# A change to a kernel

A Trainium2 kernel in raw Bass. Each change is traced through the code before it is run; then its result is given, and at the end why.

## The inputs

From the reference program:

~~~python
D_MODEL = 1024
BATCH = 1
SEQ = 256
DEPTH = 2
GRID_W = 64
CTX_LEN = 256
N_BRANCH = 3
BRANCH_W = 512
ML_HEADS = 8
ML_DH = 64
ML_W = ML_HEADS * ML_DH
ML_QK_W = 2 * ML_W
CONV_K = 5
MLA_HEADS = 8
Q_LORA = 384
KV_LORA = 256
NOPE_D = 64
ROPE_D = 32
QK_D = NOPE_D + ROPE_D
MLA_DV = 64
RET_HEADS = 8
RET_DK = 32
RET_DV = 64
RET_W = RET_HEADS * RET_DV
N_EXPERTS = 16
EXPERT_FF = 1024
CAP_FACTOR = 2
CHUNK = 128
QBLK = 128
ROPE_BASE = 10000.0
EPS = 1e-6
PROJ_WIDTHS = (ML_QK_W, ML_W, ML_W, 4 * ML_HEADS, Q_LORA, KV_LORA, ROPE_D,
               RET_HEADS * RET_DK, RET_HEADS * RET_DK, RET_W, RET_W, N_BRANCH * D_MODEL)
N_IN = sum(PROJ_WIDTHS)
kernel_name = 'hybrid_mlstm_mla_retention_ecmoe_dit'
_drawn_inputs = setup_inputs
def setup_inputs(seed: int = 0) -> dict:
    key = jax.random.key(seed)
    ks = jax.random.split(key, 32)
    f32 = jnp.float32
    nrm = lambda k, shape: jax.random.normal(k, shape, f32)
    w = lambda k, shape, fan_in, s=1.0: nrm(k, shape) * (s * fan_in ** -0.5)
    gain = lambda k, shape: 1.0 + 0.02 * nrm(k, shape)
    bias = lambda k, shape: 0.02 * nrm(k, shape)
    D = D_MODEL
    b_in = bias(ks[9], (DEPTH, N_IN))
    goff = ML_QK_W + 2 * ML_W
    fb = jnp.linspace(3.0, 6.0, ML_HEADS, dtype=f32) + bias(ks[10], (DEPTH, 2, ML_HEADS))
    b_in = b_in.at[:, goff + ML_HEADS:goff + 2 * ML_HEADS].set(fb[:, 0])
    b_in = b_in.at[:, goff + 3 * ML_HEADS:goff + 4 * ML_HEADS].set(fb[:, 1])
    return {
        'x': nrm(ks[0], (BATCH, SEQ, D)),
        'c': nrm(ks[1], (BATCH, D)),
        'ctx': nrm(ks[2], (BATCH, CTX_LEN, D)),
        'c_ctx': nrm(ks[3], (D,)),
        'ada_w': w(ks[4], (DEPTH, D, 6 * D), D, 0.5),
        'ada_b': bias(ks[5], (DEPTH, 6 * D)),
        'norm1_w': gain(ks[6], (DEPTH, D)),
        'norm2_w': gain(ks[7], (DEPTH, D)),
        'w_in': w(ks[8], (DEPTH, D, N_IN), D),
        'b_in': b_in,
        'conv_w': w(ks[11], (DEPTH, CONV_K, ML_QK_W), CONV_K),
        'conv_b': bias(ks[12], (DEPTH, ML_QK_W)),
        'ml_norm_w': gain(ks[13], (DEPTH, ML_W)),
        'mla_qa_norm': gain(ks[14], (DEPTH, Q_LORA)),
        'mla_wq_b': w(ks[15], (DEPTH, Q_LORA, MLA_HEADS * QK_D), Q_LORA),
        'mla_kva_norm': gain(ks[16], (DEPTH, KV_LORA)),
        'mla_wkv_b': w(ks[17], (DEPTH, KV_LORA, MLA_HEADS * (NOPE_D + MLA_DV)), KV_LORA),
        'q_norm_w': gain(ks[18], (DEPTH, QK_D)),
        'k_norm_w': gain(ks[19], (DEPTH, QK_D)),
        'ret_norm_w': gain(ks[20], (DEPTH, RET_W)),
        'w_branch': w(ks[21], (DEPTH, N_BRANCH, BRANCH_W, D), BRANCH_W),
        'w_out': w(ks[22], (DEPTH, D, D), D),
        'router_w': w(ks[23], (DEPTH, D, N_EXPERTS), D),
        'exp_w1': w(ks[24], (DEPTH, N_EXPERTS, D, EXPERT_FF), D),
        'exp_w3': w(ks[25], (DEPTH, N_EXPERTS, D, EXPERT_FF), D),
        'exp_w2': w(ks[26], (DEPTH, N_EXPERTS, EXPERT_FF, D), EXPERT_FF),
    }
def setup_inputs(seed=0):
    import zlib
    import numpy as np
    out = dict(_drawn_inputs(seed))
    spreads = {}
    factors = {'norm1_w': 6.828,
     'norm2_w': 5.903,
     'conv_b': 64.0,
     'ml_norm_w': 33.172,
     'mla_qa_norm': 8.0,
     'mla_kva_norm': 8.0,
     'q_norm_w': 8.0,
     'k_norm_w': 8.0,
     'ret_norm_w': 8.0}
    for name, (base, spread) in spreads.items():
        noise = np.random.default_rng([zlib.crc32(name.encode()), seed]).standard_normal(out[name].shape)
        drawn = base * np.exp(spread * noise) if base else spread * noise
        out[name] = __import__('jax').numpy.asarray(drawn.astype(out[name].dtype))
    for name, factor in factors.items():
        out[name] = (out[name] * factor).astype(out[name].dtype)
    return out
~~~

## The kernel

This version passes the check below. Parts that the changes do not touch are left out, as marked.

~~~python
import concourse.bass as bass
from concourse import mybir
from contextlib import ExitStack
F32 = mybir.dt.float32
BF16 = mybir.dt.bfloat16
ALU = mybir.AluOpType
ACT = mybir.ActivationFunctionType
AX = mybir.AxisListType
P = 128
D = 1024
KD = D // P
CT, LT = 256, 256
T = CT + LT
NT = T // P
DEPTH = 2
H = 8
W = 512
DH = 64
Q_LORA, KV_LORA, NOPE, ROPE, QK = 384, 256, 64, 32, 96
RK = 32
E, FF, CAP = 16, 1024, 32
EPS = 1e-6
# ... lines 23 to 28 stand in the diff
VB_N = 53
class Signal:
    def __init__(self, sem):
        self.sem, self.base, self.total = sem, 0, 0
    def inc(self, n=1):
        self.total += n
        return self.sem, n
    def reach(self, n):
        return self.sem, self.base + n
# ... lines 38 to 49 left out
        tiles = range(s, NT)
    else:
        tiles = {0: (0, 2, 3), 1: (0, 1, 2, 3), 2: (2,), 3: (2, 3)}[s]
    return [t for t in tiles if not last or t >= 2]
def build_program(nc, a, out):
    ctx = ExitStack()
    with ctx:
        def sb(name, shape, dt=F32):
            return ctx.enter_context(nc.sbuf_tensor(name, shape, dt))
        ring = sb("ring", [P, SLOTS, SLOT])
        xT = sb("xT", [P, KD, T])
        hT = sb("hT", [P, KD, T])
# ... lines 62 to 65 left out
        rope = sb("rope", [P, 2, 2, ROPE])
# ... lines 67 to 73 left out
        bank = [ctx.enter_context(nc.psum_tensor(f"bank{i}", [P, 512], F32)) for i in range(8)]
        ident, ones = consts[:, 0:P], consts[:, P:2 * P]
# ... lines 76 to 89 left out
        S = Signals(("pe", "act", "dve", "pool", "weights_used", "small_loaded", "stored", "rows_ready",
            "w_ready", "p_ready", "pv_done", "scores_ready", "num_read", "dve_step", "act_step",
            "even_table", "odd_table", "sel_ready", "gathered", "selT_done", "w13_done", "silu_done",
            "hid_ready", "hidT_done", "hidT_ready", "ys_ready", "scattered", "x_added",
            "xs_ready", "selT_ready", "max_ready", "exp_ready", "pT_done", "pT_ready", "gate_pe", "gate_act",
            "gate_dve", "masked_ready", "norm_pe", "norm_act", "norm_dve",
            "x_loaded", "mod_rows_ready", "mod_turned", "mod_added", "vectors_turned"))
        slot_loaded = [ctx.enter_context(nc.semaphore(f"slot_loaded{i}")) for i in range(SLOTS)]
        def link(eng, sig, ins):
            ins.then_inc(*sig.inc())
            eng.wait_ge(*sig.latest())
        def stage():
            for s in S.all:
                s.base = s.total
            return nc.Block(no_gpsimd_drain=True)
        def region(at, *shape):
# ... lines 106 to 113 left out
            if len(shape) == 4:
                return v.rearrange("p (a b c d) -> p a b c d", a=shape[0], b=shape[1], c=shape[2])
# ... lines 116 to 124 stand in the diff
            ada = k_major(a["ada_w"][l])
            add(("ada", l, r), [ada[:, :, j * 512:(j + 1) * 512] for j in range(4 * r, 4 * r + 4)])
# ... lines 127 to 134 stand in the diff
            if l == 0:
                add_modulation(0, 1)
            add_w_in("o", C_O, 512)
            if l == 0:
                add_modulation(0, 2)
# ... lines 140 to 156 stand in the diff
                w1, w3, w2 = (k_major(a[x][l, e]) for x in ("exp_w1", "exp_w3", "exp_w2"))
# ... lines 158 to 176 stand in the diff
                self.rows_a, self.rows_b = work[0:VA_N, at:at + P], work[0:VB_N, at + P:at + 2 * P]
            def load(self, pool):
                l = self.l
                def rows(dst, at, src):
                    pool.dma_start(dst[at:at + src.shape[0], :], src).then_inc(*S.small_loaded.inc(16))
# ... lines 182 to 194 left out
            def turn(self, pe, b):
                nc.tensor.transpose(b[:, 0:VA_N], self.rows_a, ident[0:VA_N, 0:VA_N])
                nc.tensor.transpose(b[:, P:P + VB_N], self.rows_b, ident[0:VB_N, 0:VB_N]) \
                    .then_inc(*S.vectors_turned.inc())
            def store(self, dve, b):
                dve.wait_ge(*S.vectors_turned.reach(1))
                nc.vector.tensor_copy(vA[:, self.l, :], b[:, 0:VA_N])
                link(dve, S.dve_step, nc.vector.tensor_copy(vB[:, self.l, :], b[:, P:P + VB_N]))
# ... lines 203 to 219 left out
            def copy_rows(self, act):
                if self.i:
                    act.wait_ge(*S.mod_turned.reach(self.i))
                act.wait_ge(S.weights_used.sem, self.n0 + 4)
                nc.scalar.copy(self.rows, self.a[:, :]).then_inc(*S.mod_rows_ready.inc())
            def turn(self, pe):
                pe.wait_ge(*S.mod_rows_ready.reach(self.i + 1))
                if self.i:
                    pe.wait_ge(*S.mod_added.reach(self.i))
                for i in range(4):
                    ins = nc.tensor.transpose(self.b[:, i * P:(i + 1) * P], self.rows[:, i * P:(i + 1) * P], ident)
                ins.then_inc(*S.mod_turned.inc())
# ... lines 232 to 250 left out
        with stage() as block:
            vectors = Vectors(0, 4608)
            shifts = Modulation(0, 0, 0, 5120, bank[4], bank[5])
            @block.sync
            def _(sp):
                for dst, src in (
                        (consts[:, :], a["consts"]),
                        (cond_rows[0:KD, :], a["c_ctx"].rearrange("(k p) -> k p", p=P)),
                        (cond_rows[KD:2 * KD, :], a["c"].rearrange("b (k p) -> (b k) p", p=P)),
# ... lines 260 to 268 stand in the diff
                nc.gpsimd.memset(eps[:, :], EPS).then_inc(*S.pool.inc())
                vectors.load(pool)
                for dst, src in ((mask_in, a["masks"]), (rope[:, :, :, :], a["rope"]), (slot_no[:, :], a["slot_no"])):
                    pool.dma_start(dst, src).then_inc(*S.small_loaded.inc(16))
# ... lines 273 to 290 left out
            def _(act):
                act.wait_ge(*S.pool.reach(2))
                act.wait_ge(*S.pe.reach(1))
                nc.scalar.activation(condT[:, :, 0:2], bank[7][:, 0:2 * KD].rearrange("p (s k) -> p k s", s=2),
                                     ACT.Silu).then_inc(*S.act.inc())
                shifts.copy_rows(act)
# ... lines 297 to 326 left out
                def _(pe):
                    for k in range(KD):
                        pe.wait_ge(*S.act.reach(k + 1))
                        ins = nc.tensor.matmul(bank[0][:, q0:], ones, square[:, k, q0:], start=(k == 0),
                                               stop=(k == KD - 1))
                    ins.then_inc(*S.pe.inc())
# ... lines 333 to 343 left out
        def token_major(pe, jobs, banks, g=0):
# ... lines 345 to 358 left out
        YA, YB, YC = 12544, 12544 + 2048, 12544 + 4096
        yT = region(YA, 12, T)
        def add_bias(dve, banks, jobs, bias, g=0, jobs_before=0, after={}):
# ... lines 362 to 376 left out
        def load_bias(pool, l, dst, col, n):
            pool.dma_start(dst, a["b_in"][l, col:col + n].partition_broadcast(P)) \
                .then_inc(*S.small_loaded.inc(16))
# ... lines 380 to 391 left out
        def project_a(l, last):
            q_tiles = [2, 3] if last else [0, 1, 2, 3]
            n_g, n_qk, n_o, n_v = (first[key, l] for key in ("g", "qk", "o", "v"))
# ... lines 395 to 397 left out
            rounds = [] if l else [Modulation(0, 1, 0, YC, bank[2], bank[3]), Modulation(0, 2, 1, YC, bank[2], bank[3])]
# ... lines 399 to 402 left out
            g4 = g_pre.rearrange("p t (g h) -> p t g h", g=4)
# ... lines 404 to 410 stand in the diff
                    nc.gpsimd.memset(region(9408, 512), 0.0).then_inc(*S.pool.inc())
                    nc.gpsimd.memset(pad[:, :, :, :], 0.0).then_inc(*S.pool.inc())
                    nc.gpsimd.memset(v_aug[:, :, :, DH:DH + 1], 1.0).then_inc(*S.pool.inc())
                    nc.gpsimd.memset(stack[:, :, :], 0.0).then_inc(*S.pool.inc())
                @block.tensor
                def _(pe):
                    def running_sums():
                        pe.wait_ge(*S.gate_dve.reach(2))
                        for d in range(2):
                            rows = slice(32 * d, 32 * d + 32)
                            for t in range(NT):
                                cols = slice(t * P, (t + 1) * P)
# ... lines 423 to 730 left out
            def turn(self, pe):
                pe.wait_ge(*S.norm_dve.reach(3))
                for i in range(self.nq):
                    for f in range(4):
                        ins = nc.tensor.transpose(bank[4 + i][:, f * P:(f + 1) * P],
                                                  self.flat[:, self.t0 + i, f * P:(f + 1) * P], ident)
                    ins.then_inc(*S.norm_pe.inc())
            def store(self, dve):
                for i in range(self.nq):
                    dve.wait_ge(*S.norm_pe.reach(i + 1))
                    t = self.t0 + i
                    nc.vector.tensor_tensor(yT[:, self.y_out:self.y_out + 4, t * P:(t + 1) * P],
                                            bank[4 + i][:, :].rearrange("p (f t) -> p f t", f=4),
                                            vB[:, self.l, VB[self.vec]:VB[self.vec] + 4].unsqueeze(2).broadcast_to([P, 4, P]),
                                            ALU.mult).then_inc(*S.norm_dve.inc())
# ... lines 746 to 751 left out
        def project_b(l, last):
            q_tiles = [2, 3] if last else [0, 1, 2, 3]
            n0 = first["b", l]
# ... lines 755 to 760 left out
            norm = HeadNorm(l, last, h_sum, o_gate, region(0, NT, W), 0, "mln")
# ... lines 762 to 768 stand in the diff
                    nc.gpsimd.memset(sums, 1.0).then_inc(*S.pool.inc())
                @block.tensor
                def _(pe):
# ... lines 772 to 774 left out
                    pe.wait_ge(*S.norm_dve.reach(3 + len(q_tiles)))
                    for i, (src, width, t, _) in enumerate(lows):
                        pe.wait_ge(*S.p_ready.reach(i + 1))
# ... lines 778 to 828 left out
        def mla_heads(l, last):
            q_tiles = [2, 3] if last else [0, 1, 2, 3]
            n0 = first["bh", l]
# ... lines 832 to 837 left out
            jobs = [("q", t) for t in q_tiles] + [("k", t) for t in range(NT)]
# ... lines 839 to 845 stand in the diff
                        pool.dma_start(norm_w[:, i, :], a[x][l].partition_broadcast(P)) \
                            .then_inc(*S.small_loaded.inc(16))
                @block.tensor
                def _(pe):
                    def product(i):
# ... lines 851 to 857 left out
                        src, w, ks, cols = (qlT, wq, 3, 384) if kind == "q" else (kvT, wkv, 2, 512)
# ... lines 859 to 892 left out
                def _(dve):
                    dve.wait_ge(*S.small_loaded.reach(32))
                    for i, (kind, t) in enumerate(jobs):
# ... lines 896 to 924 left out
                        else:
                            link(dve, S.dve_step, nc.vector.tensor_tensor(sq, sq, w, ALU.mult))
                            nc.vector.tensor_copy(x[:, :, 0:NOPE], sq[:, :, 0:NOPE])
# ... lines 928 to 945 stand in the diff
                            pe.wait_ge(*S.exp_ready.reach(i - 1))
                        nc.tensor.matmul(bank[i % 2][:, 0:keys(t)], qT[0:QK, h, t * P:(t + 1) * P],
                                         kT[0:QK, h, 0:keys(t)], start=True, stop=True).then_inc(*S.scores_ready.inc())
                    def values(i):
                        t, h = jobs[i]
                        pe.wait_ge(*S.pT_ready.reach(i + 1))
# ... lines 952 to 957 left out
                        ins.then_inc(*S.pv_done.inc())
                    score(0)
# ... lines 960 to 965 stand in the diff
                        for s in range(keys(t) // P):
                            ins = nc.tensor.transpose(bank[2 + i % 2][:, s * P:(s + 1) * P],
                                                      probs[:, i % 2, s * P:(s + 1) * P], ident)
# ... lines 969 to 980 stand in the diff
                        t, h = jobs[i]
                        dve.wait_ge(*S.pv_done.reach(i + 1))
# ... lines 983 to 988 stand in the diff
                            sums_out(i - 2)
                        link(dve, S.dve_step, nc.vector.reduce_max(st[:, i % 2, 0:1], bank[i % 2][:, 0:keys(t)],
                                                                   axis=AX.X))
# ... lines 992 to 1010 stand in the diff
                        act.wait_ge(*S.max_ready.reach(i + 1))
                        if i >= 2:
                            act.wait_ge(*S.pT_done.reach(i - 1))
# ... lines 1014 to 1092 stand in the diff
            table_loaded = (S.even_table, S.odd_table)
            with stage() as block:
                @block.gpsimd
                def _(pool):
                    for h in range(H):
                        if h >= 2:
                            pool.wait_ge(*S.p_ready.reach(NT * (h - 1)))
                        pool.dma_start(decay[:, h % 2], a["decay"][h]).then_inc(*table_loaded[h % 2].inc(16))
                @block.tensor
                def _(pe):
                    def scores(h):
                        at = RK * (h % 4)
# ... lines 1105 to 1129 left out
                def _(dve):
                    for h in range(H):
# ... lines 1132 to 1134 left out
                        for s in range(NT):
                            if h:
                                dve.wait_ge(*S.pv_done.reach(NT * (h - 1) + s + 1))
# ... lines 1138 to 1143 left out
                            else:
                                o, x = ret_ring[:, s, CT:], bank[b + 2][:, (s - 2) * CT:(s - 1) * CT]
                                tab = decay[:, h % 2, 0, off:off + CT]
# ... lines 1147 to 1152 stand in the diff
                                       bank[6 + h % 2][:, t0 * DH:NT * DH].rearrange("p (t d) -> p t d", d=DH)) \
                            .then_inc(*S.num_read.inc())
        def merge_branches(l, last):
# ... lines 1156 to 1172 stand in the diff
                            arrived(pe, at + 1)
# ... lines 1174 to 1184 left out
                        if d < 3:
                            ins.then_inc(*S.pv_done.inc())
                        else:
# ... lines 1188 to 1193 stand in the diff
                            arrived(pe, m0 + d // 4)
# ... lines 1195 to 1200 left out
                        if d % 4 < 3:
                            ins.then_inc(*S.pT_done.inc())
                        else:
                            ins.then_inc(*S.weights_used.inc())
                @block.scalar
                def _(act):
                    norm.square(act)
# ... lines 1208 to 1213 stand in the diff
                            act.wait_ge(*S.dve.reach(i - 1))
                        nc.scalar.activation(sig[:, i % 2, lo:], bank[i % 2][:, lo:], ACT.Sigmoid,
                                             bias=vA[:, l, f:f + 1]).then_inc(*S.act.inc())
                @block.vector
                def _(dve):
                    norm.centre(dve)
# ... lines 1220 to 1231 stand in the diff
                        else:
                            link(dve, S.dve_step, nc.vector.tensor_tensor(tmp[:, i % 2, lo:], sig[:, i % 2, lo:],
                                                                          bank[2 + i % 2][:, lo:], ALU.mult))
                            nc.vector.tensor_tensor(m, m, tmp[:, i % 2, lo:], ALU.add).then_inc(*S.dve.inc())
                    for d in range(KD):
                        if d % 4 < 3:
                            dve.wait_ge(*S.pT_done.reach(d - d // 4 + 1))
                        else:
                            dve.wait_ge(S.weights_used.sem, m0 + d // 4 + 1)
# ... lines 1241 to 1258 left out
        def route(l, last):
# ... lines 1260 to 1274 left out
            with stage() as block:
                @block.gpsimd
                def _(pool):
                    pool.dma_start(router, a["router_w"][l].rearrange("(k p) e -> p k e", p=P)) \
                        .then_inc(*S.small_loaded.inc(16))
                    nc.gpsimd.memset(one_row, 1.0).then_inc(*S.pool.inc())
                    nc.gpsimd.memset(select[:, :, :, :], 0.0).then_inc(*S.pool.inc())
                    nc.gpsimd.memset(weight[:, :, :], 0.0).then_inc(*S.pool.inc())
# ... lines 1283 to 1333 left out
                def _(dve):
# ... lines 1335 to 1370 left out
                    for i in range(0, len(gathers), 2):
                        src, dst = gathered_out(i)
                        dve.wait_ge(*S.gathered.reach(i + 1))
                        nc.vector.tensor_copy(dst, src).then_inc(*S.x_added.inc())
        def experts(l, last):
            tiles = [2, 3] if last else [0, 1, 2, 3]
            t0, s0 = tiles[0], tiles[0] // 2
            ns, nt, lo = 2 - s0, len(tiles), t0 * P
            M = CAP * ns
            n0 = first["moe", l]
            def weights_at(j, k4, cols):
                return slot_view(n0 + j, k4, cols)
# ... lines 1383 to 1388 stand in the diff
                            src = a[("exp_w1", "exp_w3", "exp_w1", "exp_w3", "exp_w2", "exp_w2")[j]][l]
                            k4 = (0, 0, 1, 1, 0, 1)[j]
# ... lines 1391 to 1399 stand in the diff
                        for half in range(2):
                            for s in range(s0, 2):
                                at = 64 * half + CAP * (s - s0)
# ... lines 1403 to 1423 left out
                def _(pe):
# ... lines 1425 to 1438 left out
                    with pe.Fori(0, E // 2) as i:
                        for b in range(2):
                            e = 2 * i + b
                            pe.wait_ge(S.sel_ready.sem, S.sel_ready.base + e + 1)
# ... lines 1443 to 1449 stand in the diff
                                        st, en = kh == 0 and k == 0, kh == 1 and k == 3
# ... lines 1451 to 1457 left out
                                ins.then_inc(S.weights_used.sem, 2)
# ... lines 1459 to 1463 left out
                            for k in range(KD):
                                ins = nc.tensor.transpose(bank[4][:, k * 64:k * 64 + M], hid[0:M, k * P:(k + 1) * P],
                                                          ident[0:M, 0:M])
                            ins.then_inc(S.hidT_done.sem, 1)
# ... lines 1468 to 1474 stand in the diff
                                        ins = nc.tensor.matmul(bank[5][64 * c:64 * c + M, :], hidT[:, b, 4 * kh + k, 0:M],
                                                               w2[:, k, c * 512:(c + 1) * 512],
                                                               start=(kh == 0 and k == 0), stop=(kh == 1 and k == 3))
                                ins.then_inc(S.weights_used.sem, 1)
# ... lines 1479 to 1542 left out
        def store_latents():
            rows = region(0, 2, D)
            with stage() as block:
                @block.tensor
                def _(pe):
                    for i in range(4):
                        for j in range(4):
                            ins = nc.tensor.transpose(bank[i][:, j * P:(j + 1) * P],
                                                      xT[:, 4 * (i % 2) + j, CT + (i // 2) * P:CT + (i // 2 + 1) * P], ident)
                        ins.then_inc(*S.pe.inc())
                @block.vector
                def _(dve):
                    for i in range(4):
                        dve.wait_ge(*S.pe.reach(i + 1))
                        nc.vector.tensor_copy(rows[:, i // 2, (i % 2) * 512:(i % 2 + 1) * 512], bank[i][:, :]) \
                            .then_inc(*S.dve.inc())
                @block.sync
                def _(sp):
                    dst = out.rearrange("b (t p) d -> p (b t) d", p=P)
                    for t in range(2):
                        sp.wait_ge(*S.dve.reach(2 * t + 2))
                        sp.dma_start(dst[:, t, :], rows[:, t, :]).then_inc(*S.stored.inc(16))
                    sp.wait_ge(*S.stored.reach(32))
        for l in range(DEPTH):
# ... lines 1567 to 1569 left out
            project_a(l, last)
# ... lines 1571 to 1578 stand in the diff
# ... lines 1579 to 1584 left out
def shape_constants(np):
    i = np.arange(P)
    f32 = np.float32
    before = (i[:, None] <= i[None, :]).astype(f32)
    after = (i[:, None] >= i[None, :]).astype(f32)
# ... lines 1590 to 1596 left out
    rope = np.stack([np.concatenate([cos[0], cos[0], cos[1], cos[1]], 1),
                     np.concatenate([-sin[0], sin[0], -sin[1], sin[1]], 1)], 1)
    rope = rope.reshape(2, P, 2, ROPE).transpose(1, 0, 2, 3)
    g = np.log1p(-np.exp2(-5.0 - np.arange(H)))
    dt = (np.arange(3 * P)[None, :] - P - i[:, None]).astype(np.float64)
    decay = np.zeros((H, P, 2, 3 * P))
# ... lines 1603 to 1627 left out
~~~

## The check

Each version is built for the chip and then run in the instruction-level simulator with its race detector on. The run must end, and the outputs must be finite and agree with the reference within bounds. A version can fail by a data race, a semaphore race, a deadlock, NaN or inf, wrong values, a read of memory that it has not written, or a refusal by the build. The simulator fills memory that was never written with NaN and refuses most reads of bytes that still belong to an earlier tile.

## Change 1, to the kernel above

~~~diff
--- before.py
+++ after.py
@@ -23,6 +23,7 @@
 C_QK, C_V, C_O, C_G, C_QL, C_KV = 0, 1024, 1536, 2048, 2080, 2464
 C_RQ, C_RV, C_RG, C_LOG = 2752, 3264, 3776, 4288
 SLOTS, SLOT = 6, 4096
+C_SLOT = 4
 VA = dict(ada=0, n1=48, n2=56, bqk=64, blog=72, cb=96)
 VA_N = 104
 VB = dict(cw=0, qa=40, kva=43, mln=45, retn=49)
@@ -116,9 +117,17 @@
             return v
         loads = []
         first = {}
-        def add(key, srcs):
+        slot_of, last_user, turn_of = [], [], []
+        in_slot = [[] for _ in range(SLOTS)]
+        def add(key, srcs, slots=range(SLOTS)):
             first[key] = len(loads)
-            loads.extend(srcs)
+            for src in srcs:
+                slot = min(slots, key=lambda i: in_slot[i][-1] if in_slot[i] else i - SLOTS)
+                slot_of.append(slot)
+                last_user.append(in_slot[slot][-1] if in_slot[slot] else None)
+                turn_of.append(len(in_slot[slot]))
+                in_slot[slot].append(len(loads))
+                loads.append(src)
         def k_major(src):
             return src.rearrange("(k p) n -> p k n", p=P)
         def add_modulation(l, r):
@@ -127,8 +136,8 @@
         add_modulation(0, 0)
         for l in range(DEPTH):
             w_in = k_major(a["w_in"][l])
-            def add_w_in(key, c, n):
-                add((key, l), [w_in[:, :, c:c + n]])
+            def add_w_in(key, c, n, slots=range(SLOTS)):
+                add((key, l), [w_in[:, :, c:c + n]], slots)
             add_w_in("g", C_G, 32)
             add_w_in("qk", C_QK, 512)
             add_w_in("qk2", C_QK + 512, 512)
@@ -140,17 +149,16 @@
             add_w_in("v", C_V, 512)
             add(("b", l), [w_in[:, :, c:c + n] for c, n in ((C_QL, 384), (C_KV, 288))])
             add(("bh", l), [k_major(a["mla_wq_b"][l]), k_major(a["mla_wkv_b"][l])])
-            for i, (key, c) in enumerate((("rqk", C_RQ), ("rv", C_RV), ("rg", C_RG))):
-                add_w_in(key, c, 512)
-                if l == 0:
-                    add_modulation(1, i)
-            merge = []
-            for n in range(3):
-                for c in range(2):
-                    col = C_LOG + n * D + c * 512
-                    merge.append(w_in[:, :, col:col + 512])
-                    merge.append(k_major(a["w_branch"][l, n])[:, :, c * 512:(c + 1) * 512])
-            add(("merge", l), merge)
+            for key, c in (("rqk", C_RQ), ("rv", C_RV), ("rg", C_RG)):
+                add_w_in(key, c, 512, range(C_SLOT))
+            for i in range(6):
+                n, c = divmod(i, 2)
+                col = C_LOG + n * D + c * 512
+                add(("merge", l, i), [w_in[:, :, col:col + 512],
+                                      k_major(a["w_branch"][l, n])[:, :, c * 512:(c + 1) * 512]],
+                    range(C_SLOT if i < 2 else SLOTS))
+                if l == 0 and i in (1, 2, 3):
+                    add_modulation(1, i - 1)
             add(("out", l), [k_major(a["w_out"][l])[:, :, c * 512:(c + 1) * 512] for c in range(2)])
             experts = []
             for e in range(E):
@@ -158,19 +166,23 @@
                 experts += [w1[:, 0:4], w3[:, 0:4], w1[:, 4:8], w3[:, 4:8], w2[:, 0:4], w2[:, 4:8]]
             add(("moe", l), experts)
         def slot_view(n, k, cols):
-            return ring[:, n % SLOTS, 0:k * cols].rearrange("p (k n) -> p k n", k=k)
-        def load(sp, n):
-            if n >= len(loads):
-                return
-            if n >= SLOTS:
-                sp.wait_ge(S.weights_used.sem, n - SLOTS + 1)
-            src = loads[n]
-            sp.dma_start(slot_view(n, src.shape[1], src.shape[2]), src).then_inc(slot_loaded[n % SLOTS], 16)
-        def run_ahead(sp, key, next_key):
-            for n in range(first[key] + SLOTS, first[next_key] + SLOTS):
-                load(sp, n)
+            return ring[:, slot_of[n], 0:k * cols].rearrange("p (k n) -> p k n", k=k)
+        issued = [0]
+        def run_ahead(sp, next_key, slots=range(SLOTS)):
+            end = first[next_key] if next_key in first else len(loads)
+            while issued[0] < len(loads):
+                n = issued[0]
+                if (last_user[n] is not None and last_user[n] >= end) or slot_of[n] not in slots:
+                    break
+                if last_user[n] is not None:
+                    sp.wait_ge(S.weights_used.sem, last_user[n] + 1)
+                sp.dma_start(slot_view(n, loads[n].shape[1], loads[n].shape[2]), loads[n]) \
+                    .then_inc(slot_loaded[slot_of[n]], 16)
+                issued[0] += 1
+        def loaded_count(n):
+            return slot_loaded[slot_of[n]], 16 * (turn_of[n] + 1)
         def arrived(pe, n):
-            pe.wait_ge(slot_loaded[n % SLOTS], 16 * (n // SLOTS + 1))
+            pe.wait_ge(*loaded_count(n))
         class Vectors:
             def __init__(self, l, at):
                 self.l = l
@@ -260,9 +272,7 @@
                         (x_rows[:, 0:2, :], a["ctx"].rearrange("b (t p) d -> p (b t) d", p=P)),
                         (x_rows[:, 2:4, :], a["x"].rearrange("b (t p) d -> p (b t) d", p=P))):
                     sp.dma_start(dst, src).then_inc(*S.x_loaded.inc(16))
-                for n in range(SLOTS):
-                    load(sp, n)
-                run_ahead(sp, ("ada", 0, 0), ("g", 0))
+                run_ahead(sp, ("g", 0))
             @block.gpsimd
             def _(pool):
                 nc.gpsimd.memset(condT[:, :, :], 0.0).then_inc(*S.pool.inc())
@@ -404,7 +414,7 @@
             with stage() as block:
                 @block.sync
                 def _(sp):
-                    run_ahead(sp, ("g", l), ("b", l))
+                    run_ahead(sp, ("b", l))
                 @block.gpsimd
                 def _(pool):
                     load_bias(pool, l, bias_a, C_V, 1056)
@@ -762,7 +772,7 @@
             with stage() as block:
                 @block.sync
                 def _(sp):
-                    run_ahead(sp, ("b", l), ("bh", l))
+                    run_ahead(sp, ("bh", l))
                 @block.gpsimd
                 def _(pool):
                     load_bias(pool, l, bias_b, C_QL, 672)
@@ -839,7 +849,7 @@
             with stage() as block:
                 @block.sync
                 def _(sp):
-                    run_ahead(sp, ("bh", l), ("rqk", l))
+                    run_ahead(sp, ("rqk", l), range(C_SLOT))
                 @block.gpsimd
                 def _(pool):
                     for i, x in enumerate(("q_norm_w", "k_norm_w")):
@@ -928,18 +938,53 @@
                             link(dve, S.dve_step, rope_halves(sq[:, :, NOPE:], x[:, :, NOPE:], tmp, rope[:, t - 2], H))
                             nc.vector.tensor_tensor(x[:, :, NOPE:], x[:, :, NOPE:], tmp, ALU.add) \
                                 .then_inc(*S.dve.inc())
-        def mla_attention(l, last):
+        slot_a, slot_b = ring[:, C_SLOT, :], ring[:, C_SLOT + 1, :]
+        rqk = slot_a[:, 0:2048].rearrange("p (t w) -> p t w", t=NT)
+        v_ret = slot_a[:, 2048:4096].rearrange("p (t h d) -> p t h d", t=NT, h=H)
+        s_gate = slot_b[:, 0:2048].rearrange("p (t w) -> p t w", t=NT)
+        bias_c, spare = slot_b[:, 2048:3584], slot_b[:, 3584:4096]
+        rT = region(2048, 4, T)
+        h_ret = region(0, NT, H, DH)
+        decay = region(8192, 2, 2, 3 * P)
+        ret_ring = region(9728, 4, T)
+        def attention_and_project_c(l, last):
             q_tiles = [2, 3] if last else [0, 1, 2, 3]
             probs, pT = region(8192, 2, T), region(9216, 2, T)
             y = region(10240, NT, W)
             st = region(12416, 2, 4)
             jobs = [(t, h) for t in q_tiles for h in range(H)]
             scale = QK ** -0.5
+            n_qk, n_v, n_g = (first[key, l] for key in ("rqk", "rv", "rg"))
+            tiles = [(n_qk, t, 0, rqk[:, t, :]) for t in range(NT)] + \
+                    [(n_v, t, 512, slot_a[:, 2048 + t * W:2048 + (t + 1) * W]) for t in range(NT)] + \
+                    [(n_g, t, 1024, s_gate[:, t, :]) for t in q_tiles]
+            per_job = KD * len(tiles) // len(jobs)
             def keys(t):
                 return CT if t < 2 else T
             with stage() as block:
+                @block.sync
+                def _(sp):
+                    run_ahead(sp, ("merge", l, 0), range(C_SLOT))
+                @block.gpsimd
+                def _(pool):
+                    load_bias(pool, l, bias_c, C_RQ, 1536)
                 @block.tensor
                 def _(pe):
+                    def project(first_step, last_step):
+                        for step in range(first_step, last_step):
+                            g, k = divmod(step, KD)
+                            n, t = tiles[g][:2]
+                            if k == 0:
+                                arrived(pe, n)
+                                if g >= 2:
+                                    pe.wait_ge(*S.dve.reach(g - 1))
+                            ins = nc.tensor.matmul(bank[6 + g % 2][:, :], hT[:, k, t * P:(t + 1) * P],
+                                                   slot_view(n, KD, 512)[:, k, :], start=(k == 0), stop=(k == KD - 1))
+                            if k == KD - 1:
+                                if g + 1 == len(tiles) or tiles[g + 1][0] != n:
+                                    ins.then_inc(*S.weights_used.inc())
+                                else:
+                                    ins.then_inc(*S.pe.inc())
                     def score(i):
                         t, h = jobs[i]
                         if i >= 2:
@@ -960,6 +1005,8 @@
                     for i, (t, h) in enumerate(jobs):
                         if i + 1 < len(jobs):
                             score(i + 1)
+                        middle = per_job * i + per_job // 2 + 1
+                        project(per_job * i, middle)
                         pe.wait_ge(*S.exp_ready.reach(i + 1))
                         if i >= 2:
                             pe.wait_ge(*S.pT_ready.reach(i - 1))
@@ -969,12 +1016,23 @@
                         ins.then_inc(*S.pT_done.inc())
                         if i:
                             values(i - 1)
+                        project(middle, per_job * (i + 1))
                     values(len(jobs) - 1)
+                    for t in range(NT):
+                        if t >= 2:
+                            pe.wait_ge(*S.p_ready.reach(t - 1))
+                        if t == 2:
+                            pe.wait_ge(*S.dve.reach(len(tiles)))
+                        for f in range(4):
+                            ins = nc.tensor.transpose(bank[(2, 3, 6, 7)[t]][:, f * P:(f + 1) * P],
+                                                      rqk[:, t, f * P:(f + 1) * P], ident)
+                        ins.then_inc(*S.gate_pe.inc())
                     pe.wait_ge(*S.num_read.reach(len(jobs)))
                     for j, t in enumerate(q_tiles):
                         for f in range(4):
-                            ins = nc.tensor.transpose(bank[j][:, f * P:(f + 1) * P], y[:, t, f * P:(f + 1) * P], ident)
-                        ins.then_inc(*S.pe.inc())
+                            ins = nc.tensor.transpose(bank[(0, 1, 4, 5)[j]][:, f * P:(f + 1) * P],
+                                                      y[:, t, f * P:(f + 1) * P], ident)
+                        ins.then_inc(*S.norm_pe.inc())
                 @block.vector
                 def _(dve):
                     def sums_out(i):
@@ -983,6 +1041,25 @@
                         link(dve, S.dve_step, nc.vector.reciprocal(st[:, i % 2, 3:4], st[:, i % 2, 2:3]))
                         nc.vector.tensor_scalar(y[:, t, h * DH:(h + 1) * DH], bank[4 + i % 2][:, 0:DH],
                                                 st[:, i % 2, 3:4], None, ALU.mult).then_inc(*S.num_read.inc())
+                    def pT_copy(i):
+                        dve.wait_ge(*S.pT_done.reach(i + 1))
+                        n = keys(jobs[i][0])
+                        nc.vector.tensor_copy(pT[:, i % 2, 0:n], bank[2 + i % 2][:, 0:n]).then_inc(*S.pT_ready.inc())
+                    def bias(g):
+                        n, t, b0, dst = tiles[g]
+                        if g + 1 == len(tiles) or tiles[g + 1][0] != n:
+                            dve.wait_ge(S.weights_used.sem, n + 1)
+                        else:
+                            dve.wait_ge(*S.pe.reach(g + 1 - (n - n_qk)))
+                        nc.vector.tensor_tensor(dst, bank[6 + g % 2][:, :], bias_c[:, b0:b0 + 512], ALU.add) \
+                            .then_inc(*S.dve.inc())
+                    def rotate(t):
+                        x = rqk[:, t, :].rearrange("p (h d) -> p h d", d=RK)
+                        swapped, turned = (v.rearrange("p (h d) -> p h d", d=RK) for v in (bias_c[:, 0:512], spare))
+                        link(dve, S.dve_step, rope_halves(x, turned, swapped, rope[:, t - 2], 2 * H))
+                        link(dve, S.p_ready, nc.vector.tensor_tensor(x, turned, swapped, ALU.add))
+                    dve.wait_ge(*S.small_loaded.reach(16))
+                    biased = 0
                     for i, (t, h) in enumerate(jobs):
                         dve.wait_ge(*S.scores_ready.reach(i + 1))
                         if i >= 2:
@@ -992,19 +1069,22 @@
                         nc.vector.tensor_scalar(st[:, i % 2, 1:2], st[:, i % 2, 0:1], -scale, None, ALU.mult) \
                             .then_inc(*S.max_ready.inc())
                         if i:
-                            dve.wait_ge(*S.pT_done.reach(i))
-                            tp = keys(jobs[i - 1][0])
-                            nc.vector.tensor_copy(pT[:, (i - 1) % 2, 0:tp], bank[2 + (i - 1) % 2][:, 0:tp]) \
-                                .then_inc(*S.pT_ready.inc())
+                            pT_copy(i - 1)
+                        while (biased + 1) * KD <= per_job * i:
+                            bias(biased)
+                            biased += 1
+                            if biased in (NT + 1, NT + 2):
+                                rotate(biased - NT + 1)
                     i = len(jobs)
                     sums_out(i - 2)
-                    dve.wait_ge(*S.pT_done.reach(i))
-                    nc.vector.tensor_copy(pT[:, (i - 1) % 2, :], bank[2 + (i - 1) % 2][:, :]).then_inc(*S.pT_ready.inc())
+                    pT_copy(i - 1)
+                    for g in range(biased, len(tiles)):
+                        bias(g)
                     sums_out(i - 1)
                     for j, t in enumerate(q_tiles):
-                        dve.wait_ge(*S.pe.reach(j + 1))
+                        dve.wait_ge(*S.norm_pe.reach(j + 1))
                         nc.vector.tensor_copy(yT[:, 4:8, t * P:(t + 1) * P],
-                                              bank[j][:, :].rearrange("p (f t) -> p f t", f=4))
+                                              bank[(0, 1, 4, 5)[j]][:, :].rearrange("p (f t) -> p f t", f=4))
                 @block.scalar
                 def _(act):
                     for i, (t, h) in enumerate(jobs):
@@ -1014,79 +1094,10 @@
                         nc.scalar.activation(probs[:, i % 2, 0:keys(t)], bank[i % 2][:, 0:keys(t)], ACT.Exp,
                                              bias=st[:, i % 2, 1:2], scale=scale, accum_out=st[:, i % 2, 2:3]) \
                             .then_inc(*S.exp_ready.inc())
-        rqk, rT = region(0, NT, W), region(2048, 4, T)
-        h_ret = region(0, NT, H, DH)
-        v_ret, s_gate = region(4096, NT, H, DH), region(6144, NT, W)
-        bias_c, decay = region(8192, 1536), region(8192, 2, 2, 3 * P)
-        ret_ring = region(9728, 4, T)
-        def project_c(l, last):
-            q_tiles = [2, 3] if last else [0, 1, 2, 3]
-            n_qk, n_v, n_g = (first[key, l] for key in ("rqk", "rv", "rg"))
-            jobs = [(n_qk, 512, range(NT), 0, lambda t: rqk[:, t, :]),
-                    (n_v, 512, range(NT), 512, lambda t: v_ret[:, t]),
-                    (n_g, 512, q_tiles, 1024, lambda t: s_gate[:, t, :])]
-            rounds = [Modulation(1, r, r, 11776, bank[2], bank[3]) for r in range(3)] if l == 0 else []
-            vectors = Vectors(1, 12288)
-            with stage() as block:
-                @block.sync
-                def _(sp):
-                    run_ahead(sp, ("rqk", l), ("merge", l))
-                @block.gpsimd
-                def _(pool):
-                    load_bias(pool, l, bias_c, C_RQ, 1536)
-                    if rounds:
-                        vectors.load(pool)
-                @block.tensor
-                def _(pe):
-                    for i, job in enumerate(jobs):
-                        token_major(pe, [job], 2, i * NT)
-                        if rounds:
-                            if i == 0:
-                                pe.wait_ge(*S.small_loaded.reach(16 * 12))
-                                vectors.turn(pe, bank[4])
-                            else:
-                                rounds[i - 1].turn(pe)
-                            rounds[i].product(pe)
-                    if rounds:
-                        pe.wait_ge(*S.mod_added.reach(1))
                     for t in range(NT):
-                        if t < 2:
-                            pe.wait_ge(*S.dve.reach(t + 1))
-                        else:
-                            pe.wait_ge(*S.p_ready.reach(t - 1))
-                        for f in range(4):
-                            ins = nc.tensor.transpose(bank[4 + t][:, f * P:(f + 1) * P],
-                                                      rqk[:, t, f * P:(f + 1) * P], ident)
-                        ins.then_inc(*S.pv_done.inc())
-                    if rounds:
-                        rounds[2].turn(pe)
-                @block.vector
-                def _(dve):
-                    def take_vectors(dve):
-                        vectors.store(dve, bank[4])
-                    dve.wait_ge(*S.small_loaded.reach(16 * (12 if rounds else 1)))
-                    add_bias(dve, 2, jobs, bias_c, after={NT: take_vectors, 2 * NT - 1: rounds[0].add,
-                                                          3 * NT - 1: rounds[1].add} if rounds else {})
-                    for t in (2, 3):
-                        x = rqk[:, t, :].rearrange("p (h d) -> p h d", d=RK)
-                        swapped, turned = (ret_ring[:, r, :].rearrange("p (h d) -> p h d", d=RK) for r in (t, t - 2))
-                        link(dve, S.dve_step, rope_halves(x, turned, swapped, rope[:, t - 2], 2 * H))
-                        nc.vector.tensor_tensor(x, turned, swapped, ALU.add).then_inc(*S.p_ready.inc())
-                    if rounds:
-                        rounds[2].add(dve)
-                @block.scalar
-                def _(act):
-                    for r in rounds[:2]:
-                        r.copy_rows(act)
-                    for i, t in enumerate(q_tiles):
-                        act.wait_ge(*S.dve.reach(2 * NT + i + 1))
-                        nc.scalar.activation(s_gate[:, t, :], s_gate[:, t, :], ACT.Silu)
-                    for r in rounds[2:]:
-                        r.copy_rows(act)
-                    for t in range(NT):
-                        act.wait_ge(*S.pv_done.reach(t + 1))
+                        act.wait_ge(*S.gate_pe.reach(t + 1))
                         nc.scalar.copy(rT[:, :, t * P:(t + 1) * P],
-                                       bank[4 + t][:, :].rearrange("p (f t) -> p f t", f=4))
+                                       bank[(2, 3, 6, 7)[t]][:, :].rearrange("p (f t) -> p f t", f=4))
         def retention(l, last):
             t0 = 2 if last else 0
             lo = t0 * P
@@ -1147,6 +1158,7 @@
                             nc.vector.tensor_tensor(o, x, tab, ALU.mult).then_inc(*S.p_ready.inc())
                 @block.scalar
                 def _(act):
+                    nc.scalar.activation(s_gate[:, t0:, :], s_gate[:, t0:, :], ACT.Silu)
                     for h in range(H):
                         act.wait_ge(*S.pv_done.reach(NT * (h + 1)))
                         nc.scalar.copy(h_ret[:, t0:, h, :],
@@ -1156,17 +1168,24 @@
             lo = CT if last else 0
             merged, sig, tmp = region(2048, KD, T), region(8192, 2, T), region(9728, 2, T)
             norm = HeadNorm(l, last, h_ret, s_gate, ret_ring, 8, "retn")
-            n0 = first["merge", l]
+            rounds = [Modulation(1, r, r, 9216, bank[4], bank[5]) for r in range(3)] if l == 0 else []
+            vectors = Vectors(1, 11776)
             jobs = [(n, c, d) for n in range(3) for c in range(2) for d in range(4)]
             m0 = first["out", l]
             with stage() as block:
                 @block.sync
                 def _(sp):
-                    run_ahead(sp, ("merge", l), ("moe", l))
+                    run_ahead(sp, ("moe", l), range(C_SLOT))
+                    sp.wait_ge(*S.norm_dve.reach(3))
+                    run_ahead(sp, ("moe", l))
+                @block.gpsimd
+                def _(pool):
+                    if rounds:
+                        vectors.load(pool)
                 @block.tensor
                 def _(pe):
                     for i, (n, c, d) in enumerate(jobs):
-                        at = n0 + 2 * (2 * n + c)
+                        at = first["merge", l, 2 * n + c]
                         cols = slice(d * P, (d + 1) * P)
                         if d == 0:
                             arrived(pe, at)
@@ -1188,6 +1207,14 @@
                             ins.then_inc(*S.weights_used.inc(2))
                         if i == 3:
                             norm.turn(pe)
+                        if rounds and d == 3 and i // 4 in (1, 2, 3):
+                            if i == 7:
+                                pe.wait_ge(*S.norm_dve.reach(3 + norm.nq))
+                                pe.wait_ge(*S.small_loaded.reach(16 * 11))
+                                vectors.turn(pe, bank[6])
+                            rounds[i // 4 - 1].product(pe)
+                        if rounds and i in (8, 12, 16):
+                            rounds[i // 4 - 2].turn(pe)
                     pe.wait_ge(*S.dve.reach(len(jobs)))
                     for d in range(KD):
                         if d % 4 == 0:
@@ -1208,6 +1235,8 @@
                     for i, (n, c, d) in enumerate(jobs):
                         if i == 2:
                             norm.root(act)
+                        if rounds and i in (8, 12, 16):
+                            rounds[i // 4 - 2].copy_rows(act)
                         f = VA["blog"] + n * KD + c * 4 + d
                         act.wait_ge(*S.pe.reach(i + 1))
                         if i >= 2:
@@ -1220,12 +1249,16 @@
                     for i, (n, c, d) in enumerate(jobs):
                         if i in (1, 3, 5):
                             (norm.variance, norm.scale_and_gate, norm.store)[i // 2](dve)
+                        if rounds and i == 8:
+                            vectors.store(dve, bank[6])
+                        if rounds and i in (9, 13, 17):
+                            rounds[i // 4 - 2].add(dve)
                         m = merged[:, 4 * c + d, lo:]
                         dve.wait_ge(*S.act.reach(i + 1))
                         if d < 3:
                             dve.wait_ge(*S.pv_done.reach(i - i // 4 + 1))
                         else:
-                            dve.wait_ge(S.weights_used.sem, n0 + 2 * (i // 4 + 1))
+                            dve.wait_ge(S.weights_used.sem, first["merge", l, i // 4] + 2)
                         if n == 0:
                             nc.vector.tensor_tensor(m, sig[:, i % 2, lo:], bank[2 + i % 2][:, lo:], ALU.mult) \
                                 .then_inc(*S.dve.inc())
@@ -1383,6 +1416,7 @@
             with stage() as block:
                 @block.sync
                 def _(sp):
+                    assert issued[0] == n0 + 6
                     with sp.Fori(0, E - 1) as e:
                         for j in range(6):
                             sp.wait_ge(S.weights_used.sem, n0 + 6 * e + j + 1)
@@ -1391,9 +1425,9 @@
                             sp.dma_start(weights_at(j, 4, 1024),
                                          src[bass.ds(e + 1, 1), k4 * 512:(k4 + 1) * 512, :]
                                          .rearrange("e (k p) n -> p (e k) n", p=P)) \
-                                .then_inc(slot_loaded[(n0 + j) % SLOTS], 16)
-                    for n in range(n0 + 6 * E, n0 + 6 * E + SLOTS):
-                        load(sp, n)
+                                .then_inc(slot_loaded[slot_of[n0 + j]], 16)
+                    issued[0] += 6 * (E - 1)
+                    run_ahead(sp, ("g", l + 1))
                 @block.gpsimd
                 def _(pool):
                     def stage_in(e, b):
@@ -1443,7 +1477,7 @@
                             pe.wait_ge(S.hid_ready.sem, S.hid_ready.base + 2 * e + 2)
                             for kh in range(2):
                                 for j in (2 * kh, 2 * kh + 1):
-                                    pe.wait_ge(slot_loaded[(n0 + j) % SLOTS], 16 * ((n0 + j) // SLOTS + 1) + 16 * e)
+                                    pe.wait_ge(slot_loaded[slot_of[n0 + j]], loaded_count(n0 + j)[1] + 16 * e)
                                 w1, w3 = weights_at(2 * kh, 4, 1024), weights_at(2 * kh + 1, 4, 1024)
                                 for c in range(2):
                                     for k in range(4):
@@ -1468,7 +1502,7 @@
                             pe.wait_ge(S.hidT_ready.sem, S.hidT_ready.base + e + 2)
                             for kh in range(2):
                                 j = 4 + kh
-                                pe.wait_ge(slot_loaded[(n0 + j) % SLOTS], 16 * ((n0 + j) // SLOTS + 1) + 16 * e)
+                                pe.wait_ge(slot_loaded[slot_of[n0 + j]], loaded_count(n0 + j)[1] + 16 * e)
                                 w2 = weights_at(j, 4, 1024)
                                 for k in range(4):
                                     for c in range(2):
@@ -1571,8 +1605,7 @@
             mlstm(l, last)
             project_b(l, last)
             mla_heads(l, last)
-            mla_attention(l, last)
-            project_c(l, last)
+            attention_and_project_c(l, last)
             retention(l, last)
             merge_branches(l, last)
             normalise(l, 1, q0)
~~~

### Trace

**Step 1, the hunks in order.**
- `C_SLOT = 4` is added.
- `add` assigns slots by least recent use and records `slot_of`, `last_user` and `turn_of`.
- Load order: `rqk`, `rv`, `rg` and the first two merge pairs are held to slots 0-3. The layer-1 modulation loads move behind merge pairs 1, 2 and 3.
- `run_ahead` issues in order until a load's previous user lies in a later stage or its slot is excluded. `arrived` uses `loaded_count`.
- The callers in the first stage, `project_a`, `project_b` and `mla_heads` change arguments.
- `attention_and_project_c` fuses two stages: `rqk`, `v_ret`, `s_gate`, `bias_c`, `spare` in ring slots 4 and 5; projections in banks 6 and 7; `gate_pe`, `norm_pe`, `p_ready`, `dve`, `pe`.
- Silu of `s_gate` moves to `retention`.
- `merge_branches` takes the modulation rounds (work 9216, banks 4 and 5) and vectors (work 11776, bank 6).
- `experts` uses the recorded slots and an assert.

**Step 2, slots in layer 0.** Loads 0-20 fall round robin: 16 in slot 4, 17 in 5, 18-20 in 0-2. Then `rqk` 21 takes slot 3 (last 15), `rv` 22 slot 0, `rg` 23 slot 1, merge 24-27 slots 2, 3, 0, 1. Modulation 28-31 takes 4, 5, 2, 3; 32 and 33 take 0 and 1; 34-37 take 4, 5, 2, 3; 38 and 39 take 0 and 1; 40-43 take 4, 5, 2, 3; 44-47 take 0, 1, 4, 5; out 48 and 49 take 2 and 3; experts from 50 take 0, 1, 4, 5, 2, 3 with period six. Thus `slot_of[n0 + j]` holds for every expert, and each slot gains 16 per expert, as `loaded_count(n0 + j)[1] + 16 * e` expects.

**Step 3, slots in layer 1.** Loads 146-154 take 0, 1, 4, 5, 2, 3, 0, 1, 4. `rqk` 155 takes 2, `rv` 156 takes 3, `rg` 157 takes 0; 158-161 take 1, 2, 3, 0; 162 is the first in slot 5. Experts start at 172 with six distinct slots. Slot 4's load 154 is consumed in `mla_heads`, a stage earlier than `rqk` is written there.

**Step 4, can the loader stall or miscount?** `project_b` (end 19) stops at 23, whose last user is 19. `mla_heads` (end 21) reaches 24 and stops at 25. Attention (end 24) issues 25-27 and stops at 28, slot 4. In merge the first call adds nothing, then `sp.wait_ge(*S.norm_dve.reach(3))` precedes 28. PE needs only 24 and 25 before DVE reaches the gate at job 3, so this is no cycle. The merge call ends at 55, since 56 has last user 50; `issued[0] == n0 + 6` holds. In layer 1 it ends at 177, and the assert holds again. After the loop `issued` is 146, and 146-151 are issued; in layer 1 it equals `len(loads)` (268), the missing key's case. Users consume in load order, so counting by `weights_used` remains meaningful.

**Step 5, projection counts.** Layer 0 has 12 tiles and 32 jobs: `per_job` 3, 96 steps exactly. Layer 1 has 10 tiles and 16 jobs: 5, 80 steps. `bias(0)` waits `pe` 1; `bias(4)` waits 4+1-1 = 4 (three from tiles 0-2 plus tile 4); `bias(8)` waits 7. Tiles 3, 7 and the final one wait `weights_used`. All agree.

**Step 6, deadlock between PE and DVE?** `bias(g)` runs in DVE iteration i with 8(g+1) <= per_job*i, so it needs PE through job i-1. PE tile g starts in job floor(8g/3) and needs `bias(g-2)`, at iteration ceil(8(g-1)/3), which is no later. For 5 per job the tight cases are g=3 (4 and 4) and g=8 (12 and 12). Each such DVE iteration needs only PE jobs before it, and the first half of `project` stands before no result of the same DVE iteration. At the end `pT_copy(31)` precedes `bias(11)`, and PE's `values(31)` needs just the copy. The cycle does not form.

**Step 7, rotation.** Is `rqk[:, 2]` complete when DVE reads it? `rotate(2)` follows `bias(4)`; tile 4 waited `dve.reach(3)`, so `bias(2)` has finished. `rotate(3)` follows `bias(5)`, and tile 5 waited for four. Scratch `bias_c[:, 0:512]` was last read by `bias(3)` at iteration 11, while `rotate(2)` runs at 14, with linked DVE waits between. Its second use is behind `link(dve, S.p_ready, ...)`. Later biases read columns from 512 up. `spare` is 512 wide, enough for 16 heads of 32.

**Step 8, banks in the fused stage.** Scores use 0 and 1, probabilities 2 and 3, values 4 and 5, projections 6 and 7. Tile g waits for `bias(g-2)` on the same bank. The closing `rqk` transposes use 2 and 3 after `values` waited on the final `pT_ready`, and 6 and 7 after `S.dve.reach(len(tiles))`. The `y` transposes use 0, 1, 4, 5 after `num_read` reaches all jobs. ACT has finished with 0 and 1 because PE waited on `exp_ready`.

**Step 9, `rT` at 2048..4096.** The placement of `qT`, `kT` and the values is left out. Could ACT overwrite keys still being read? The copies wait `gate_pe`, incremented after every score and value matmul; the Trainium skill's TensorE page says matmuls complete in program order. That closes it for any attention operand PE reads. `probs`, `pT` and `y` lie from 8192 upwards.

**Step 10, slots 4 and 5 as data.** `bias_c` is loaded into slot 5 after its last weight was used, and `small_loaded.reach(16)` guards the reads. `s_gate` gets Silu in `retention` over `t0:`, exactly the tiles written. The next loads into these slots wait for the gate multiply's count. `rqk` ends with the fused stage's closing transposes and `v_ret` with `retention`.

**Step 11, merge memory.** `sig` ends at 9216, the rows take 9216..9728, `tmp` and `ret_ring` start at 9728, `ret_ring` ends at 11776, and the vectors take 11776..12032, below 12544. `HeadNorm`'s statistics scratch is left out; no printed line puts it in these ranges.

**Step 12, merge order.** Products follow i = 7, 11, 15, matching loads 28, 34, 40. Before the first, PE waits `norm_dve` 3+4, so banks 4-7 are read out; DVE's `store` at job 5 needs only `norm.turn` after job 3. `vectors.turn` waits 16*11: the former 12 less the bias. `turn` for round 0 after i = 8 waits `mod_rows_ready`, so bank 4 is free before i = 11. ACT copies at 8, 12, 16 and DVE adds at 9, 13, 17, each needing earlier PE work only. `vectors.store` at 8 precedes the first add. The DVE wait `first["merge", l, i // 4] + 2` gives 26, 28, 34, matching the increments. The output loop waits for all 24 DVE jobs, covering banks 4-6. The body of `Modulation.product` is left out.

**Step 13, weighing.** No fault was found in the printed lines. The riskiest new access is the use of ring slots 4 and 5 as data while the loader runs ahead; `slot_of[n] not in slots` together with `norm_dve.reach(3)` closes it. The remaining doubt is the unseen scratch of `HeadNorm` and `Modulation`. The forecast is a pass.

Verdict before the run: it passes the check (chance of passing: 82 in 100).

### Result

The version passed the check.

## Why change 1 passed

A near version failed with a data race:

~~~text
RaceCondition: Single-core race (core 0)
READ(ring) without proper synchronization with prior op WRITE(ring) that updates slot_loaded5 to 64, but this READ only waited on slot_loaded5 >= 48. The prior op is SDMA packets on HWDGE queue of SP (qSPDynamicHW) engines 0,1,2,3,4,5,6,7,8,9,10,11,12,13,14,15 (#32 on engine 0).
Prior Instruction I-3878 :  SP DMACopy wait:S[weights_used]>=18 out=[dt.float32@ring_set+20480:[[24576, 128], [512, 4], [1, 512]]] in=[dt.float32@in_w_branch_set+512:[[1024, 128], [131072, 4], [1, 512]]] queue=qSPDynamicHW mode=Copy oob_is_err=True cce_op=AluOpType.bypass single_packet=False ant_dge_precooked=True  update:S[slot_loaded5]+=16
[cut]
~~~

From that version to this one:

~~~diff
--- before.py
+++ after.py
@@ -157,5 +157,5 @@
                 add(("merge", l, i), [w_in[:, :, col:col + 512],
                                       k_major(a["w_branch"][l, n])[:, :, c * 512:(c + 1) * 512]],
-                    range(C_SLOT if i == 0 else SLOTS))
+                    range(C_SLOT if i < 2 else SLOTS))
                 if l == 0 and i in (1, 2, 3):
                     add_modulation(1, i - 1)
@@ -1176,4 +1176,6 @@
                 @block.sync
                 def _(sp):
+                    run_ahead(sp, ("moe", l), range(C_SLOT))
+                    sp.wait_ge(*S.norm_dve.reach(3))
                     run_ahead(sp, ("moe", l))
                 @block.gpsimd
~~~

The place most easily broken is slot 5 of `ring`. In this version it holds `s_gate`, which `merge_branches` still reads through `HeadNorm`, while the loader may refill the slot. `weights_used` cannot protect it: load 29's recorded user is load 17, whose weights were consumed long before, and the DVE's read of `s_gate` never counts there.

The wait protects it; the slot line lets loads 26 and 27 be issued before that wait. `range(C_SLOT if i < 2 else SLOTS)` puts loads 26 and 27 in slots 0 and 1. The restricted `run_ahead` then stops at load 28 (slot 4), and `sp.wait_ge(*S.norm_dve.reach(3))` precedes the unrestricted call.

In the near version `i == 0` sent loads 26 and 27 to slots 4 and 5, and merge called `run_ahead(sp, ("moe", l))` at once. The message fits: offset 20480 is 5 × 4096, the source is `w_branch` at column 512 (load 27), its wait is `weights_used>=18` for load 17, and `slot_loaded5` goes 48 to 64. The cut message does not name the reader; the gate's read of `s_gate` is likely. The wait is the essential line: with the slot change alone, load 29 would still overwrite slot 5 (not run). The rule is the code's own: a load must wait for the slot's last reader, weights or not.

On a chip. No chip run of this version is shown, and a pass in the simulator leaves that open.

The trace in hindsight. The forecast was right. Step 10 decided it, with step 4: loads into slots 4 and 5 wait for the gate multiply's count, and jobs 0 to 3 need only loads 24 and 25, so the wait makes no cycle. Recounted slots, `issued` values 56, 146 and 268, and the tight cases at tiles 3 and 8 agree. Steps 9, 11 and 12 left open the placement of `qT` and `kT`, the scratch of `HeadNorm` and the body of `product`; step 10 takes the third `norm_dve` increment from lines left out. The pass settles these for the simulator only.

To carry over. When ring slots are lent to ordinary data, check that the loader's next write to each such slot waits for the data's last reader, because the count recorded for the slot's previous weights, consumed before the data was written, says nothing about that reader.
